# A change to a kernel

A Trainium2 kernel in raw Bass. Each change is traced through the code before it is run; then its result is given, and at the end why.

## The inputs

From the reference program:

~~~python
D_MODEL = 2048
BATCH = 1
SEQ = 256
DEPTH = 2
D_MIX = D_MODEL
ATT_GROUPS = ((128, 1), (512, 4), (2048, 16))
N_ATT_GROUPS = len(ATT_GROUPS)
ATT_WIDTH = D_MIX // 4
ATT_HEAD_DIM = 64
ATT_HEADS = ATT_WIDTH // ATT_HEAD_DIM
ATT_QKV = N_ATT_GROUPS * ATT_WIDTH
ROT_DIM = ATT_HEAD_DIM // 4
ROPE_THETA = 500000.0
ATT_BLOCK = 128
SGU_WIDTH = D_MIX // 4
SGU_GROUPS = 4
SGU_GROUP_DIM = SGU_WIDTH // SGU_GROUPS
SGU_CHUNK = 128
MLSTM_WIDTH = D_MIX - ATT_WIDTH - SGU_WIDTH
MLSTM_HEADS = 4
MLSTM_HEAD_DIM = MLSTM_WIDTH // MLSTM_HEADS
MLSTM_CHUNK = 128
CONV_WIDTH = 4
LN_EPS = 1e-5
SPLIT_SIZES = (
    ATT_QKV, ATT_QKV, ATT_QKV, ATT_WIDTH,
    SGU_WIDTH, SGU_WIDTH, SGU_WIDTH,
    MLSTM_WIDTH, MLSTM_WIDTH, MLSTM_WIDTH,
    MLSTM_WIDTH, MLSTM_WIDTH,
    MLSTM_HEADS, MLSTM_HEADS,
)
D_IN = sum(SPLIT_SIZES)
kernel_name = 'hybrid_dilated_attn_sgu_mlstm_deepnorm'
F32 = jnp.float32
_drawn_inputs = setup_inputs
def setup_inputs(seed: int = 0) -> dict:
    key = jax.random.key(seed)
    ks = jax.random.split(key, 16)
    beta = (8.0 * DEPTH) ** -0.25
    x = jax.random.normal(ks[0], (BATCH, SEQ, D_MODEL), F32)
    positions = jnp.broadcast_to(jnp.arange(SEQ, dtype=jnp.int32)[None, :], (BATCH, SEQ))
    w_in = jax.random.normal(ks[1], (DEPTH, D_MODEL, D_IN), F32) * D_MODEL ** -0.5
    sgu_ln_g = 1.0 + 0.1 * jax.random.normal(ks[2], (DEPTH, SGU_WIDTH), F32)
    sgu_ln_b = 0.1 * jax.random.normal(ks[3], (DEPTH, SGU_WIDTH), F32)
    w_spatial = jax.random.normal(ks[4], (DEPTH, SGU_GROUPS, SGU_CHUNK, SGU_CHUNK), F32) * SGU_CHUNK ** -0.5
    b_spatial = 1.0 + 0.1 * jax.random.normal(ks[5], (DEPTH, SGU_GROUPS, SGU_CHUNK), F32)
    conv_w = jax.random.normal(ks[6], (DEPTH, CONV_WIDTH, 2 * MLSTM_WIDTH), F32) * CONV_WIDTH ** -0.5
    conv_b = 0.01 * jax.random.normal(ks[7], (DEPTH, 2 * MLSTM_WIDTH), F32)
    b_igate = 0.1 * jax.random.normal(ks[8], (DEPTH, MLSTM_HEADS), F32)
    b_fgate = jnp.linspace(3.0, 6.0, MLSTM_HEADS, dtype=F32)[None, :] + 0.1 * jax.random.normal(ks[9], (DEPTH, MLSTM_HEADS), F32)
    head_norm_g = 1.0 + 0.1 * jax.random.normal(ks[10], (DEPTH, MLSTM_WIDTH), F32)
    w_out = jax.random.normal(ks[11], (DEPTH, D_MIX, D_MODEL), F32) * (D_MIX ** -0.5) * beta
    ln_g = 1.0 + 0.1 * jax.random.normal(ks[12], (DEPTH, D_MODEL), F32)
    ln_b = 0.1 * jax.random.normal(ks[13], (DEPTH, D_MODEL), F32)
    return {'x': x, 'positions': positions, 'w_in': w_in, 'sgu_ln_g': sgu_ln_g, 'sgu_ln_b': sgu_ln_b,
            'w_spatial': w_spatial, 'b_spatial': b_spatial, 'conv_w': conv_w, 'conv_b': conv_b,
            'b_igate': b_igate, 'b_fgate': b_fgate, 'head_norm_g': head_norm_g, 'w_out': w_out,
            'ln_g': ln_g, 'ln_b': ln_b}
def setup_inputs(seed=0):
    import zlib
    import numpy as np
    out = dict(_drawn_inputs(seed))
    spreads = {}
    factors = {'sgu_ln_g': 7.908,
     'sgu_ln_b': 8.0,
     'b_spatial': 5.623,
     'conv_b': 8.0,
     'b_igate': 64.0,
     'head_norm_g': 2.72}
    for name, (base, spread) in spreads.items():
        noise = np.random.default_rng([zlib.crc32(name.encode()), seed]).standard_normal(out[name].shape)
        drawn = base * np.exp(spread * noise) if base else spread * noise
        out[name] = __import__('jax').numpy.asarray(drawn.astype(out[name].dtype))
    for name, factor in factors.items():
        out[name] = (out[name] * factor).astype(out[name].dtype)
    return out
~~~

## The kernel

This version passes the check below. Parts that the changes do not touch are left out, as marked.

~~~python
from contextlib import ExitStack
import concourse.bass as bass
from concourse import mybir
F32, F32R, I32 = mybir.dt.float32, mybir.dt.float32r, mybir.dt.int32
ALU, ACT, AX = mybir.AluOpType, mybir.ActivationFunctionType, mybir.AxisListType
P = 128
DEPTH, SEQ, D = 2, 256, 2048
TT = SEQ // P
KT = D // P
BW = 512
KC = 2
CH = KT // KC
RING = 4
GROUPS, HEADS, HD = 3, 8, 64
DILATION = (1, 4, 16)
WINDOW = (128, 512, 2048)
PAIRS = HEADS // 2
ORDER = (1, 2, 0)
NCOMP = 2
RES = 4
LEN = SEQ // RES
SLOTS = TT * PAIRS
QUADRANTS = ((0, 0), (1, 0), (0, 1), (1, 1))
ROT = 8
ROPE_THETA = 500000.0
MH, MD = 4, 256
SG, SGD = 4, 128
NG = 2 * MH
EPS = 1e-5
ALPHA = (2.0 * DEPTH) ** 0.25
SCALE = HD ** -0.5
MSCALE = MD ** -0.5
# ... lines 33 to 39 stand in the diff
Q_GATES, Q_SU, Q_SV, Q_CONV, Q_MV, Q_MG1, Q_SG, Q_OUT = 13, 14, 15, 16, 20, 22, 23, 24
QBLK = 28
OUT_ORDER = (0, 1, 4, 5, 6, 7, 2, 3)
XP = D // BW
PIECES = ((0, 1), (1, 1), (0, 0), (1, 0), (2, 1), (2, 0), (3, 1), (3, 0))
UNITS = tuple((c, 1, 2) for c in range(4)) + tuple((c, 0, 1) for c in range(4)) + tuple((c, 0, TT) for c in range(4, CH))
AHEAD = (0, N_LOOP, N_OUT + XP - 1)
class Own:
    def __init__(self, eng, sem):
        self.eng, self.sem, self.n = eng, sem, 0
    def __call__(self, ins):
# ... lines 51 to 57 stand in the diff
            return ctx.enter_context(nc.sbuf_tensor(name, shape, dt))
        def sem(name):
            return ctx.enter_context(nc.semaphore(name))
        w_raw = sb("w_raw", [P, RING, KC, BW])
        w_hi = sb("w_hi", [P, RING, KC, BW], F32R)
        w_lo = sb("w_lo", [P, RING, KC, BW], F32R)
        xT_hi = sb("xT_hi", [P, KT, SEQ], F32R)
        xT_lo = sb("xT_lo", [P, KT, SEQ], F32R)
        xres = sb("xres", [P, TT, D])
        mix = sb("mix", [P, TT, D])
        store = sb("store", [P, 3, TT, BW])
        z = sb("z", [P, 2, TT, BW])
        with nc.sbuf_tensor("ahead", [P, 2, RING, KC, BW], F32R) as ahead:
# ... lines 71 to 95 left out
        ident = sb("ident", [P, P])
# ... lines 97 to 122 left out
        wspT = sb("wspT", [P, SG, P])
        sgb = sb("sgb", [P, 2, BW])
        hg = sb("hg", [P, 2, BW])
        bsp = sb("bsp", [P, SG])
# ... lines 127 to 144 stand in the diff
        gem = sb("gem", [MH, SEQ])
        gcol = sb("gcol", [P, 2, TT, MH])
        den = sb("den", [P, 2, TT, MH])
# ... lines 148 to 151 left out
        lnb_t = sb("lnb_t", [P, DEPTH, KT])
        ps = [ctx.enter_context(nc.psum_tensor(f"ps{i}", [P, BW], F32)) for i in range(8)]
        w_landed = [sem(f"w_landed{i}") for i in range(RING)]
# ... lines 155 to 159 left out
        gates_ps = sem("gates_ps")
        z_act, z_dve = sem("z_act"), sem("z_dve")
        xt_ps, xt_hi, xt_lo = sem("xt_ps"), sem("xt_hi"), sem("xt_lo")
# ... lines 163 to 171 stand in the diff
        qk_ps, qkT_act, qkT_dve = sem("qk_ps"), sem("qkT_act"), sem("qkT_dve")
        scored, masked, probs = sem("scored"), sem("masked"), sem("probs")
        pT_ps, pT_act, pT_dve = sem("pT_ps"), sem("pT_act"), sem("pT_dve")
# ... lines 175 to 177 left out
        comp_pv, comp_og_act, comp_og_dve = sem("comp_pv"), sem("comp_og_act"), sem("comp_og_dve")
        v_stored, vp_landed = sem("v_stored"), sem("vp_landed")
        perm_stored, perm_landed = sem("perm_stored"), sem("perm_landed")
# ... lines 181 to 187 stand in the diff
            sem("gelu_done"), sem("sv_stats"), sem("sv_root"), sem("sv_norm"), sem("sv_done"))
        sgu_ps, sgu_done = sem("sgu_ps"), sem("sgu_done")
        conv_ps, conv_bias, conv_done, conv_silu = (
# ... lines 191 to 197 left out
        centred, scaled, xa_hi, x_full, x_out = (
            sem("centred"), sem("scaled"), sem("xa_hi"), sem("x_full"), sem("x_out"))
        stored = sem("stored")
        def used(l, n, c):
            return (l * NBLK + n) * CH + c + 1 + 2 * RING
        def freed(l, n, c):
            return used(l, n, c - (2 * RING if n in AHEAD else RING))
        def hi_of(n, c):
            return ahead[:, 0, c] if n in AHEAD and c < RING else w_hi[:, c % RING]
        def lo_of(n, c):
            return ahead[:, 1, c] if n in AHEAD and c < RING else w_lo[:, c % RING]
        def xt_first(l):
# ... lines 210 to 215 stand in the diff
            return l * QBLK + q + 3
        spots = iter(range(96))
        def carry_dve():
            at = next(spots)
            return nc.vector.tensor_copy(carried[0:1, at:at + 1], eps[0:1, 0:1])
        def carry_pool():
            at = next(spots)
            nc.gpsimd.tensor_tensor(carried[0:1, at:at + 1], ident[0:1, 0:1], ident[0:1, 0:1], ALU.mult)
        last_out = D // BW - 1
        block = ctx.enter_context(nc.Block())
# ... lines 226 to 233 stand in the diff
                                             ).then_inc(first_landed[k], 16)
                            sp.sem_inc(w_landed[0], 16)
                            continue
                        if l == 0 and n == 0:
                            sp.dma_start(xt_raw[:, c * KC:(c + 1) * KC, :], x_t[:, c * KC:(c + 1) * KC, :]
                                         ).then_inc(xt_landed[c], 16)
                        sp.wait_ge(w_lo_done, (l * NBLK + n) * CH + (c + 1))
                        rows = order[c] * KC * P
                        sp.dma_start(w_raw[:, c % RING],
                                     w[l, rows:rows + KC * P, col:col + BW]
                                     .rearrange("(k p) n -> p k n", p=P)
# ... lines 245 to 256 stand in the diff
                    load(w_in, n, col * BW, plain)
                for i in range(D // BW):
                    load(w_out, N_OUT + i, i * BW, OUT_ORDER)
            for i, (t, c0) in enumerate(((1, 0), (1, 2 * BW), (0, 0), (0, 2 * BW))):
                sp.wait_ge(x_out, i + 1)
                c = slice(c0, c0 + 2 * BW)
                sp.dma_start(out[0, t * P:(t + 1) * P, c], xres[:, t, c]).then_inc(stored, 16)
            sp.wait_ge(stored, TT * 2 * 16)
        @block.tensor
        def _(pe):
            pe.sem_inc(w_used, 2 * RING)
            pe.wait_ge(consts, 1)
            for _ in range(16):
                pe.matmul(ps[7][:, 0:P], ident[:], ident[:], start=True, stop=True)
            for l in range(DEPTH):
                def chunks(n, q, s, c0, c1, order=tuple(range(CH)), tiles=tuple(range(TT)), done=w_used):
                    if c0 == 0:
                        pe.wait_ge(z_dve, taken_dve(l, q - 2))
                        if 2 <= q < Q_OUT + 2:
                            pe.wait_ge(z_act, taken_act(l, q - 2))
                    for c in range(c0, c1):
                        pe.wait_ge(w_lo_done, (l * NBLK + n) * CH + c + 1 + RING)
                        for k in range(KC):
                            for t in tiles:
                                for i, (a, b) in enumerate(((xT_hi, hi_of(n, c)), (xT_hi, lo_of(n, c)),
                                                            (xT_lo, hi_of(n, c)))):
                                    mm = pe.matmul(ps[2 * s + t][:], a[:, order[c] * KC + k, t * P:(t + 1) * P],
                                                   b[:, k], start=(c + k + i == 0),
                                                   stop=(c == CH - 1 and k == KC - 1 and i == 2))
                        if done is not None:
                            mm.then_inc(done, 1)
                def transposes(src, first, order, u, ready=()):
# ... lines 289 to 292 left out
                    for k in range(KC):
                        for t in range(TT):
                            at = order[u] * KC + k
                            tr = pe.transpose(ps[4 + u % 4][:, (k * TT + t) * P:(k * TT + t + 1) * P],
                                              src[:, t, at * P:(at + 1) * P], ident[:])
                    tr.then_inc(xt_ps, 1)
                def unit(l, i):
# ... lines 300 to 303 left out
                    at = 0
                    for k in range(c * KC, (c + 1) * KC):
                        for t in range(t0, t1):
                            tr = pe.transpose(ps[4 + i % 4][:, at * P:(at + 1) * P], xres[:, t, k * P:(k + 1) * P],
                                              ident[:])
                            at += 1
                    tr.then_inc(xt_ps, 1)
                def first_chunk():
                    pe.wait_ge(z_dve, taken_dve(0, -2))
                    for k in range(KC):
                        for i, (a, b) in enumerate(((xT_hi, hi_of(0, 0)), (xT_lo, hi_of(0, 0)), (xT_hi, lo_of(0, 0)))):
# ... lines 315 to 323 left out
                            else:
                                pe.wait_ge(first_lo, 2)
                                if k == 1:
                                    pe.wait_ge(w_lo_done, 1 + RING)
                            for t in range(TT):
                                mm = pe.matmul(ps[t][:], a[:, k, t * P:(t + 1) * P], b[:, k],
                                               start=(k + i == 0), stop=False)
                    mm.then_inc(w_used, 1)
# ... lines 332 to 339 left out
                if l == 0:
                    pe.sem_inc(xt_ps, CH)
# ... lines 342 to 371 left out
                for g in range(GROUPS):
# ... lines 373 to 375 left out
                    def head_transposes(which):
# ... lines 377 to 383 left out
                        for m in range(PAIRS):
                            for t in range(TT):
                                at = ((m % 2) * TT + t) * P
                                tr = pe.transpose(ps[4 + 2 * which + m // 2][:, at:at + P],
                                                  z[:, which, t, m * P:(m + 1) * P], ident[:])
                        tr.then_inc(qk_ps, 1)
                    def scores(p):
# ... lines 391 to 395 left out
                        for h in range(2):
# ... lines 397 to 399 left out
                            mm = pe.matmul(ps[4 + h][:, P:3 * P], qT[rows, p, P:2 * P], kT[rows, p, :],
                                           start=True, stop=True)
                        mm.then_inc(scored, 1)
                    def prob_transposes(p):
# ... lines 404 to 406 left out
                        for h in range(2):
                            for i in range(3):
                                tr = pe.transpose(ps[6 + h][:, i * P:(i + 1) * P],
                                                  pr[:, p % 2, h, i * P:(i + 1) * P], ident[:])
                        tr.then_inc(pT_ps, 1)
                    def values(p):
                        pe.wait_ge(pT_act, pair + p + 1)
                        pe.wait_ge(pT_dve, pair + p + 1)
                        for h in range(2):
# ... lines 416 to 421 left out
                            mm = pe.matmul(o[:, 3 * P + HD:4 * P], pT[:, h, 2 * P:3 * P], vA[:, 1, v],
                                           start=False, stop=True)
                        mm.then_inc(pv_done, 1)
                    def comp_scores():
                        pe.wait_ge(qkT_act, qk + 2)
                        pe.wait_ge(qkT_dve, qk + 2)
                        for j in range(TT):
                            for p in range(PAIRS):
                                at = (j * PAIRS + p) * LEN
                                for h, c in QUADRANTS:
                                    rows, r = slice(HD * h, HD * (h + 1)), 2 * j + c
                                    mm = pe.matmul(ps[4 + h][c * LEN:(c + 1) * LEN, at:at + LEN], qTr[rows, p, r, :],
                                                   kTr[rows, p, r, :], start=True, stop=True)
                        mm.then_inc(comp_scored, 1)
                    def comp_transposes():
                        pe.wait_ge(comp_probs, comp + 1)
                        for s in range(SLOTS):
                            tr = pe.transpose(ps[4 + s // PAIRS][:, (s % PAIRS) * P:(s % PAIRS + 1) * P],
                                              prC[:, s].rearrange("p h i -> p (h i)"), ident[:])
                            if s % PAIRS == PAIRS - 1:
                                tr.then_inc(comp_pT_ps, 1)
                    def comp_values():
# ... lines 444 to 446 left out
                        for j in range(TT):
                            for p in range(PAIRS):
                                s = j * PAIRS + p
                                for h, c in QUADRANTS:
                                    rows, cols = slice(HD * h, HD * (h + 1)), slice(c * LEN, (c + 1) * LEN)
                                    mm = pe.matmul(ps[6 + h][cols, s * HD:(s + 1) * HD], pTC[rows, s, cols],
                                                   vP[rows, 2 * j + c, p, :], start=True, stop=True)
                        mm.then_inc(comp_pv, 1)
# ... lines 455 to 477 left out
                    pe.wait_ge(z_act, taken_act(l, q0 + 2))
                    pe.wait_ge(z_dve, taken_dve(l, q0 + 2))
# ... lines 480 to 488 left out
                    chunks(n0 + 3, q0 + 3, 0, 5, 6)
                    values(2)
                    chunks(n0 + 3, q0 + 3, 0, 6, 7)
# ... lines 492 to 505 stand in the diff
                pe.wait_ge(g_act, l * 2 + 2)
                pe.wait_ge(og_dve, (l + 1) * PAIRS + 1)
                for a, row in enumerate((ga, gem)):
                    for t in range(TT):
                        at = (a * TT + t) * MH
                        tr = pe.transpose(ps[7][:, at:at + MH], row[:, t * P:(t + 1) * P], ident[0:MH, 0:MH])
                tr.then_inc(col_ps, 1)
                chunks(N_SV, Q_SV, 1, 3, CH)
                def conv_transposes(i):
                    pe.wait_ge(z_act, taken_act(l, Q_CONV + i))
                    pe.wait_ge(z_dve, taken_dve(l, Q_CONV + i))
# ... lines 517 to 520 left out
                    for m in range(4):
                        for t in range(TT):
                            at = ((m % 2) * TT + t) * P
                            tr = pe.transpose(ps[4 + m // 2][:, at:at + P],
                                              z[:, i % 2, t, m * P:(m + 1) * P], ident[:])
                    tr.then_inc(conv_ps, 1)
                chunks(N_CONV, Q_CONV, 0, 0, CH)
                for i in range(1, 4):
# ... lines 529 to 531 left out
                    if i == 1:
                        pe.wait_ge(sv_done, l + 1)
                        pe.wait_ge(wsp_done, l + 1)
                        for t in range(TT):
                            for s in range(SG):
                                mm = pe.matmul(ps[6 + t][:, s * P:(s + 1) * P], wspT[:, s, :],
                                               sv[:, t, s * SGD:(s + 1) * SGD], start=True, stop=True)
                        mm.then_inc(sgu_ps, 1)
# ... lines 540 to 543 left out
                def mlstm_scores(h):
# ... lines 545 to 547 left out
                    else:
                        pe.wait_ge(msc_done, l * MH + h - 1)
                    for cols, s, t0 in ((slice(0, SEQ), 0, 0), (slice(SEQ, 3 * P), 1, P)):
                        for d in range(2):
                            mm = pe.matmul(ps[4 + h % 2][:, cols], qkT[:, 8 + 2 * h + d, s * P:(s + 1) * P],
                                           qkT[:, 2 * h + d, t0:SEQ], start=(d == 0), stop=(d == 1))
                    mm.then_inc(msc_ps, 1)
# ... lines 555 to 559 left out
                pe.wait_ge(msc_done, (l + 1) * MH)
                for h in range(MH):
                    chunks(N_MG1, Q_MG1, 0, 1 + h, 2 + h)
                    if h == 0:
                        pe.wait_ge(z_act, taken_act(l, Q_MV + 1))
                        pe.wait_ge(z_dve, taken_dve(l, Q_MV + 1))
                        pe.wait_ge(sgu_done, l + 1)
                    if h >= 2:
                        pe.wait_ge(h_done, l * MH + h - 1)
# ... lines 569 to 571 left out
                    mm = pe.matmul(ps[o + 1][:, 0:MD + 1], scE[:, h, 2 * P:3 * P], vM[:, 1, h, :],
                                   start=False, stop=True)
                    mm.then_inc(mnum_ps, 1)
# ... lines 575 to 597 left out
        def _(act):
            own = Own(act, own_act)
            A = nc.scalar.activation
            for k in range(KC):
                act.dma_start(xt_raw[:, k, :], x_t[:, k, :]).then_inc(first_x[k], 16)
            act.dma_start(pos_i[:], positions[0].rearrange("(t p) -> p t", p=P),
                          allow_slow_non_contiguous=True).then_inc(pos_landed, 16)
            act.sem_inc(z_act, 1)
            for l in range(DEPTH):
                def split(n, c0, c1, l=l):
                    for c in range(c0, c1):
                        act.wait_ge(w_landed[c % RING], ((l * NBLK + n) * (CH // RING) + c // RING + 1) * 16)
                        act.wait_ge(w_used, freed(l, n, c))
                        A(hi_of(n, c), w_raw[:, c % RING], ACT.Copy).then_inc(w_hi_done, 1)
                def affine(l, i):
                    c, t0, t1 = UNITS[i]
                    act.wait_ge(xt_ps, xt_first(l) + i + 1)
                    for j in range(KC):
                        k, at = c * KC + j, j * (t1 - t0) * P
# ... lines 617 to 619 left out
                def operand(n, c0, first, order, u0=0, u1=CH):
                    for u in range(u0, u1):
# ... lines 622 to 624 left out
                        A(xT_hi[:, order[u] * KC:(order[u] + 1) * KC, :],
                          ps[4 + u % 4][:].rearrange("p (k t) -> p k t", k=KC), ACT.Copy).then_inc(xt_hi, 1)
                if l == 0:
                    for k in range(KC):
# ... lines 629 to 632 left out
                        f = A(hi_of(0, 0)[:, k], w_raw[:, 0, k], ACT.Copy)
                        f.then_inc(first_hi, 1) if k == 0 else f.then_inc(w_hi_done, 1)
                    for c in range(1, CH):
                        k = slice(c * KC, (c + 1) * KC)
                        act.wait_ge(xt_landed[c], 16)
                        A(xT_hi[:, k, :], xt_raw[:, k, :], ACT.Copy).then_inc(xt_hi, 1)
                        split(0, c, c + 1)
                    for i in range(XP):
                        c = slice(i * BW, (i + 1) * BW)
                        act.dma_start(xres[:, :, c], x[0, :, c].rearrange("(t p) n -> p t n", p=P)
                                      ).then_inc(x_landed[i], 16)
                else:
                    for c in range(5, CH):
                        split(0, c, c + 1)
# ... lines 647 to 654 stand in the diff
                for g in range(GROUPS):
                    n0, q0 = N_LOOP + g * 4, g * 4 + 1
                    pair, comp = l * PAIRS, l * NCOMP + g
                    qk = l * (GROUPS * 2) + g * 2
                    def take(n, s, dst):
# ... lines 660 to 663 left out
                        A(dst, src, ACT.Copy).then_inc(z_act, 1)
                    def transposed(which, dst, dst_r):
                        act.wait_ge(qk_ps, qk + which + 1)
                        src = ps[4 + 2 * which][:]
                        if g < NCOMP:
                            for m in range(2):
                                f = A(dst_r[:, m], src[:, m * SEQ:(m + 1) * SEQ].rearrange("p (i r) -> p r i", r=RES),
# ... lines 671 to 682 left out
                    def comp_output_copy():
                        act.wait_ge(comp_pv, comp + 1)
                        A(og[:].rearrange("p j (q h d) -> p (j q) h d", q=PAIRS, h=2)[:, :, 0, :],
                          ps[6][:].rearrange("p (s d) -> p s d", s=SLOTS), ACT.Copy).then_inc(comp_og_act, 1)
# ... lines 687 to 694 left out
                    def prob_copy(p):
                        act.wait_ge(pT_ps, pair + p + 1)
                        A(pT[:, 0, :], ps[6][:, 0:3 * P], ACT.Copy).then_inc(pT_act, 1)
                    def output_copy(p):
                        act.wait_ge(pv_done, pair + p + 1)
                        A(og[:, :, 2 * p * HD:(2 * p + 1) * HD],
                          ps[6][:, 3 * P:4 * P].rearrange("p (t c) -> p t c", t=TT), ACT.Copy).then_inc(og_act, 1)
                    if l and g == 1:
                        act.wait_ge(x_full, l * TT)
# ... lines 704 to 714 left out
                    if g < NCOMP:
# ... lines 716 to 723 left out
                        act.wait_ge(mdiff_done, l * GROUPS + g + 1)
# ... lines 725 to 748 left out
                    act.wait_ge(mdiff_done, l * GROUPS + g + 1)
                    A(factor[:], mdiff[:], ACT.Exp, scale=SCALE).then_inc(factor_done, 1)
                def take(n, s, dst):
                    act.wait_ge(w_used, used(l, n, -1))
                    src = ps[2 * s][:]
                    if len(dst.shape) == 3:
                        src = src.rearrange("p (h d) -> p h d", d=MD)
# ... lines 756 to 765 stand in the diff
                A(gtmp, gtmp, ACT.Ln, bias=one[0:MH, :]).then_inc(g_act, 1)
                split(N_SU, 7, 8)
                split(N_SV, 0, 1)
                act.wait_ge(g_dve, l * 2 + 2)
                act.dma_start(gmax_dram[l], gmax).then_inc(gmax_stored, 16)
                A(gem[:], gm, ACT.Exp, scale=-1.0).then_inc(g_act, 1)
                split(N_SV, 1, 2)
                act.wait_ge(gmax_stored, (l + 1) * 16)
                act.dma_start(gbc, gmax_dram[l].rearrange("h t -> (h t)").partition_broadcast(P).rearrange("p (h t) -> p h t", h=MH)
# ... lines 775 to 783 left out
                act.wait_ge(z_act, taken_act(l, Q_SV))
                act.wait_ge(z_dve, taken_dve(l, Q_SV))
# ... lines 786 to 791 left out
                for i in range(4):
# ... lines 793 to 807 left out
                    if i == 0:
                        A(mix[:, :, 0:BW], store[:, 0], ACT.Silu).then_inc(ag_silu, 1)
                    if i == 1:
                        A(mix[:, :, 2 * BW:3 * BW], mix[:, :, 2 * BW:3 * BW], ACT.Silu).then_inc(mg_silu, 1)
# ... lines 812 to 821 left out
                act.wait_ge(h_done, (l + 1) * MH)
# ... lines 823 to 825 left out
                A(mix[:, 0, 3 * BW:4 * BW], ps[0][:], ACT.Silu).then_inc(z_act, 1)
                act.wait_ge(z_dve, taken_dve(l, Q_MG1))
                A(mix[:, 1, 3 * BW:4 * BW], mix[:, 1, 3 * BW:4 * BW], ACT.Silu).then_inc(mg_silu, 1)
# ... lines 829 to 834 left out
                A(mix[:, 1, BW:2 * BW], ps[3][:], ACT.Silu).then_inc(z_act, 1)
# ... lines 836 to 842 left out
                def scale_piece(p, t):
# ... lines 844 to 846 left out
                    A(c, c, ACT.Copy, scale=rstd[:, 1, t, 0:1]).then_inc(scaled, 1)
# ... lines 848 to 874 left out
        def _(dve):
            own = Own(dve, own_dve)
            V = nc.vector
            TS, TTn, STT = V.tensor_scalar, V.tensor_tensor, V.scalar_tensor_tensor
            V.memset(eps[:], EPS)
# ... lines 880 to 889 stand in the diff
                    for c in range(c0, c1):
                        dve.wait_ge(w_hi_done, (l * NBLK + n) * CH + c + 1)
                        TTn(lo_of(n, c), w_raw[:, c % RING], hi_of(n, c).bitcast(F32),
                            ALU.subtract).then_inc(w_lo_done, 1)
                def affine(l, i):
# ... lines 895 to 898 left out
                    for j in range(KC):
                        k, at = c * KC + j, j * (t1 - t0) * P
                        f = STT(xT_lo[:, k, t0 * P:t1 * P], ps[4 + i % 4][:, at:at + (t1 - t0) * P],
                                lnb_t[:, l - 1, k:k + 1], xT_hi[:, k, t0 * P:t1 * P].bitcast(F32),
                                ALU.add, ALU.subtract)
                    f.then_inc(xt_lo, 1)
                def operand(n, c0, first, order, u0=0, u1=CH):
                    for u in range(u0, u1):
# ... lines 907 to 910 left out
                        TTn(xT_lo[:, k, :], ps[4 + u % 4][:].rearrange("p (k t) -> p k t", k=KC),
                            xT_hi[:, k, :].bitcast(F32), ALU.subtract).then_inc(xt_lo, 1)
                def take(n, s, dst):
# ... lines 914 to 919 left out
                    V.tensor_copy(dst, src).then_inc(z_dve, 1)
                if l == 0:
                    for k in range(KC):
# ... lines 923 to 932 left out
                        f = TTn(lo_of(0, 0)[:, k], w_raw[:, 0, k], hi_of(0, 0)[:, k].bitcast(F32), ALU.subtract)
                        f.then_inc(first_lo, 1) if k == 0 else f.then_inc(w_lo_done, 1)
                    for c in range(1, CH):
                        k = slice(c * KC, (c + 1) * KC)
                        dve.wait_ge(xt_hi, c + 1)
                        TTn(xT_lo[:, k, :], xt_raw[:, k, :], xT_hi[:, k, :].bitcast(F32), ALU.subtract
                            ).then_inc(xt_lo, 1)
                        split(0, c, c + 1)
                else:
                    for c in range(5, CH):
                        affine(l, c + 3)
# ... lines 944 to 951 stand in the diff
                    own(f)
                    dve.wait_ge(pos_landed, 16)
                    own(V.tensor_copy(pos_f[:], pos_i[:]))
                    for t in range(TT):
                        f = TS(ang[:, 0, t, :], freq[:], pos_f[:, t:t + 1], None, ALU.mult)
                    own(f)
                    own(TS(turns[:, 0], ang[:, 0], 0.15915494309189535, None, ALU.mult))
                    own(V.tensor_copy(turns_i[:, 0], turns[:, 0]))
                    own(V.tensor_copy(turns[:, 0], turns_i[:, 0]))
                    for part in (6.28125, 0.0019350051879882812, 3.019916050561733e-07):
                        own(STT(ang[:, 0], turns[:, 0], -part, ang[:, 0], ALU.mult, ALU.add))
                    own(TS(ang[:, 0], ang[:, 0], 3.1415925, -3.1415925, ALU.min, ALU.max))
                    own(STT(ang[:, 1], ang[:, 0], -1.0, ang[:, 0], ALU.mult, ALU.max))
                    TS(ang[:, 1], ang[:, 1], -1.0, 1.5707963267948966, ALU.mult, ALU.add).then_inc(tables, 1)
# ... lines 966 to 973 left out
                for g in range(GROUPS):
# ... lines 975 to 987 left out
                    def comp_maxima():
                        dve.wait_ge(comp_scored, comp + 1)
                        dve.wait_ge(merged, l * GROUPS + g + 1)
# ... lines 991 to 1012 left out
                    def score_maxima(p):
                        dve.wait_ge(scored, pair + p + 1)
                        if p == 0:
                            dve.wait_ge(mask_set, 1)
                            dve.wait_ge(merged, l * GROUPS + g + 1)
                        carry_dve()
                        for h in range(2):
                            for t, cols in ((0, slice(0, P)), (1, slice(P, 3 * P))):
                                f = V.tensor_tensor_reduce(
                                    pr[:, p % 2, h, cols], ps[4 + h][:, cols], mask[:, cols], 1.0, NEG,
                                    ALU.add, ALU.max, smax[:, t, 2 * p + h:2 * p + h + 1])
                        own(f)
                        if p == PAIRS - 1:
                            TTn(rmax_new[:], rmax, smax[:], ALU.max)
                        TS(nmax[:, :, 2 * p:2 * p + 2], smax[:, :, 2 * p:2 * p + 2], -SCALE, None,
                           ALU.mult).then_inc(masked, 1)
                    def prob_copy(p):
                        dve.wait_ge(pT_ps, pair + p + 1)
                        V.tensor_copy(pT[:, 1, :], ps[7][:, 0:3 * P]).then_inc(pT_dve, 1)
                    def output_copy(p):
# ... lines 1033 to 1042 stand in the diff
                        unshifted(1)
                    split(n0 + 1, 0, 4)
                    take(n0 + 1, 1, z[:, 0, 1, :])
                    split(n0 + 1, 4, 8)
# ... lines 1047 to 1057 stand in the diff
                        split(n0 + 3, 2, 4)
                        comp_sums()
                        split(n0 + 3, 4, 7)
                        comp_prob_copy()
# ... lines 1062 to 1082 left out
                    split(n0 + 4, 1, 2)
                    output_copy(2)
                    split(n0 + 4, 2, 3)
                    prob_copy(3)
# ... lines 1087 to 1102 stand in the diff
                own(STT(grow[:, 1, :], grow[:, 1, :], 0.0, gtmp, ALU.min, ALU.subtract))
                own(V.tensor_tensor_scan(gcum, grow[:, 1, :], zeros[:], 0.0, ALU.add, ALU.add))
                own(TTn(ga, grow[:, 0, :], gcum, ALU.subtract))
                own(V.tensor_tensor_scan(gmax, ga, zeros[:], NEG, ALU.max, ALU.add))
                TTn(gm, gcum, gmax, ALU.add).then_inc(g_dve, 1)
# ... lines 1108 to 1111 left out
                dve.wait_ge(col_ps, l + 1)
                own(V.tensor_copy(gcol[:], ps[7][:, 0:2 * TT * MH].rearrange("p (a t h) -> p a t h", a=2, t=TT)))
                for h in range(MH):
                    TS(decay[:, h, 0:SEQ], gbc[:, h, :], gcol[:, 0, 0, h:h + 1], 0.0, ALU.subtract, ALU.max)
                    f = TS(decay[:, h, SEQ:3 * P], gbc[:, h, P:SEQ], gcol[:, 0, 1, h:h + 1], 0.0,
                           ALU.subtract, ALU.max)
# ... lines 1118 to 1167 left out
                for h in range(MH):
                    split(n, 4 + h, 5 + h)
                    dve.wait_ge(msc_ps, l * MH + h + 1)
                    STT(scE[:, h, :], ps[4 + h % 2][:, 0:3 * P], MSCALE, decay[:, h, :],
                        ALU.mult, ALU.mult).then_inc(msc_done, 1)
                def head_output(h):
                    dve.wait_ge(mnum_ps, l * MH + h + 1)
                    def at(t):
# ... lines 1176 to 1184 left out
                    V.reciprocal(den[:, 1, :, h], den[:, 0, :, h]).then_inc(den_done, 1)
                    dve.wait_ge(den_done, l * MH + h + 1)
# ... lines 1187 to 1220 left out
                dve.wait_ge(z_act, taken_act(l, Q_SG))
                TTn(mix[:, :, BW:2 * BW], mix[:, :, BW:2 * BW], su[:], ALU.mult).then_inc(z_dve, 1)
                operand(N_OUT, RING, CH, OUT_ORDER, 4, CH)
                def residual(i, t):
                    if l == 0 and t == (1 if i == last_out else 0):
                        dve.wait_ge(x_landed[i], 16)
# ... lines 1227 to 1230 left out
                for i in range(last_out):
# ... lines 1232 to 1237 left out
                    f.then_inc(z_dve, 1)
                    dve.wait_ge(z_dve, taken_dve(l, Q_OUT + i))
# ... lines 1240 to 1243 left out
                def moments(i, t):
# ... lines 1245 to 1247 left out
                    else:
                        dve.wait_ge(w_used, used(l, N_OUT + last_out, CH - 1))
                        residual(last_out, t).then_inc(z_dve, 1)
                        dve.wait_ge(z_dve, taken_dve(l, Q_OUT + last_out))
                    own(statistics(last_out, t))
                    carry_dve()
                    V.bn_aggr(mv[:, t, 0, :], stats[:, t].rearrange("p a b -> p (a b)")).then_inc(ln_stats, 1)
# ... lines 1255 to 1260 left out
                def inverse(i, t):
                    dve.wait_ge(ln_root, l * TT + i + 1)
                    V.reciprocal(rstd[:, 1, t, 0:1], rstd[:, 0, t, 0:1]).then_inc(ln_rstd, 1)
                dve.wait_ge(ln_gain_landed, (l + 1) * 16)
                if l == DEPTH - 1:
                    dve.wait_ge(ln_bias_landed, (l + 1) * 16)
                    for i, t in enumerate((1, 0)):
# ... lines 1268 to 1273 left out
                        for c in halves:
                            STT(xres[:, t, c], xres[:, t, c], rstd[:, 1, t, 0:1], ln_bias[:, c],
                                ALU.mult, ALU.add).then_inc(x_out, 1)
# ... lines 1277 to 1301 left out
        def _(pool):
# ... lines 1303 to 1321 left out
            pool.sem_inc(merged, 1)
            pool.sem_inc(og_act, 1)
            for l in range(DEPTH):
                pool.wait_ge(w_used, used(l, N_LOOP, RING - 1))
                carry_pool()
                def load(dst, src):
                    pool.dma_start(dst, src).then_inc(params, 16)
# ... lines 1329 to 1343 left out
                for g in range(GROUPS):
                    q0 = g * 4 + 1
                    pair, comp = l * PAIRS, l * NCOMP + g
                    def rope(which):
                        pool.wait_ge(z_act, taken_act(l, q0 + which))
                        pool.wait_ge(z_dve, taken_dve(l, q0 + which))
# ... lines 1350 to 1352 left out
                        lo, hi = slice(0, ROT), slice(ROT, 2 * ROT)
# ... lines 1354 to 1362 left out
                    if g < NCOMP:
                        pool.wait_ge(z_act, taken_act(l, q0 + 2))
                        pool.wait_ge(z_dve, taken_dve(l, q0 + 2))
# ... lines 1366 to 1379 left out
                    pool.wait_ge(factor_done, l * GROUPS + g + 1)
# ... lines 1381 to 1417 left out
                pool.wait_ge(params, (l + 1) * 16 * N_PARAMS)
# ... lines 1419 to 1427 left out
                pool.wait_ge(params, (l + 1) * 16 * N_PARAMS)
# ... lines 1429 to 1436 left out
                G.tensor_tensor(mix[:, :, 0:BW], mix[:, :, 0:BW], oacc, ALU.mult).then_inc(mix_att, 1)
                pool.wait_ge(msc_done, (l + 1) * MH)
                carry_pool()
                pool.dma_start(ln_gain, row(ln_g, 0, D)).then_inc(ln_gain_landed, 16)
# ... lines 1441 to 1445 left out
                for t in range(TT):
                    v = mix[:, t, 2 * BW:4 * BW].rearrange("p (a c) -> p a c", a=2)
                    f = G.tensor_tensor(v, v, store[:, 1:3, t, :], ALU.mult)
# ... lines 1449 to 1451 left out
                pool.dma_start(ln_bias, row(ln_b, 0, D)).then_inc(ln_bias_landed, 16)
def kernel(x, positions, w_in, sgu_ln_g, sgu_ln_b, w_spatial, b_spatial, conv_w, conv_b,
           b_igate, b_fgate, head_norm_g, w_out, ln_g, ln_b):
    import numpy as np
    import concourse.bacc as bacc
    from concourse.bass_utils import run_bass_kernel_spmd
    nc = bacc.Bacc("TRN2", target_bir_lowering=False, num_devices=1)
# ... lines 1459 to 1465 stand in the diff
        "b_spatial": np.transpose(b_spatial, (0, 2, 1)),
        "conv_w": np.transpose(np.reshape(conv_w, (DEPTH, 4, KT, P)), (0, 3, 2, 1)),
        "conv_b": np.transpose(np.reshape(conv_b, (DEPTH, KT, P)), (0, 2, 1)),
        "head_g": head_norm_g, "ln_g": ln_g, "ln_b": ln_b,
        "ln_b_t": np.transpose(np.reshape(ln_b, (DEPTH, KT, P)), (2, 0, 1)),
    }
    arrays = {f"{k}_dram": np.ascontiguousarray(v) for k, v in arrays.items()}
    args = [nc.dram_tensor(k, v.shape, mybir.dt.from_np(v.dtype), kind="ExternalInput").ap()
            for k, v in arrays.items()]
    out = nc.dram_tensor("out_dram", (1, SEQ, D), F32, kind="ExternalOutput").ap()
    hybrid_layers(nc, *args, out)
    result = run_bass_kernel_spmd(nc, [arrays], core_ids=[0])
    return result.results[0]["out_dram"]
~~~

## The check

Each version is built for the chip and then run in the instruction-level simulator with its race detector on. The run must end, and the outputs must be finite and agree with the reference within bounds. A version can fail by a data race, a semaphore race, a deadlock, NaN or inf, wrong values, a read of memory that it has not written, or a refusal by the build. The simulator fills memory that was never written with NaN and refuses most reads of bytes that still belong to an earlier tile. The race detector takes semaphore waits and drains, with what follows from them, as order. Queue order serves between TensorE's matmuls and transposes, except in the row-tile case below; on another engine it does not order a compute instruction's write after an earlier compute instruction's read, whatever the distance. It also counts as data races, when nothing orders them, two engines on one PSUM bank and 32-partition quadrant, reads included; two matmuls from different row tiles of one tiling mode into one bank and quadrant; and two Pool instructions in which different Q7 cores both read or both write the same 16 partitions, the cores being counted from each operand's start partition. A wait on an engine's compute instruction covers its earlier compute instructions. Most reads of SBUF or PSUM bytes last written under another tensor's name are refused, padding included.

## Change 1, to the kernel above

~~~diff
--- before.py
+++ after.py
@@ -33,7 +33,8 @@
 NEG = -3.0e38
 N_PARAMS = 9
 AQ, AK, AV, AG, SU, SV, SGATE, MQ, MK, MV, MO, MG = 0, 3, 6, 9, 10, 11, 12, 13, 15, 17, 19, 21
-GATES = 23 * BW
+KH = D // 2
+GATE_PIECES = {(0, 1): 2, (0, 2): 2, (1, 0): 2, (1, 1): 2, (1, 2): 2, (2, 0): 2, (2, 1): 2, (2, 2): 2}
 N_LOOP = 1
 N_SU, N_SV, N_CONV, N_MV, N_MG1, N_SG, N_OUT = 13, 14, 15, 19, 21, 22, 23
 NBLK = 27
@@ -51,7 +52,7 @@
         self.n += 1
         ins.then_inc(self.sem, 1)
         self.eng.wait_ge(self.sem, self.n)
-def hybrid_layers(nc, x, x_t, positions, w_in, w_out, gate_bias, sgu_g, sgu_b, w_spatial, b_spatial,
+def hybrid_layers(nc, x, x_t, positions, w_in, gate_w, w_out, gate_bias, sgu_g, sgu_b, w_spatial, b_spatial,
                   conv_w, conv_b, head_g, ln_g, ln_b, ln_b_t, out):
     with ExitStack() as ctx:
         def sb(name, shape, dt=F32):
@@ -127,18 +128,16 @@
         cw = sb("cw", [P, KT, 4])
         cb = sb("cb", [P, KT])
         gbias = sb("gbias", [MH, 2])
-        gw_raw = sb("gw_raw", [P, KT, NG])
-        gw = sb("gw", [P, KT * 2 * NG + P], F32R)
-        gw_hi, gw_lo = (gw[:, 0:KT * 2 * NG].rearrange("p (k i g) -> p k i g", k=KT, i=2)[:, :, i, :]
-                        for i in range(2))
-        gpart = z[0:MH, 1].rearrange("p t c -> p (t c)")[:, 0:3 * SEQ].rearrange("p (i t) -> p i t", i=3)
+        gate_rows = [mix[:, 0, 0:KH], mix[:, 0, KH:D], mix[:, 1, 0:KH]]
+        gate_junk = mix[:, 1, KH:D]
+        gate_acc = sb("gate_acc", [P, TT, 2, NG])
+        gate_sum = sb("gate_sum", [P, TT, NG])
         gbc = z[:, 1].rearrange("p t (h c) -> p (t h) c", c=SEQ)
         v_dram = nc.dram_tensor("v_dram", (DEPTH, NCOMP, SEQ, BW), F32, kind="Internal").ap()
         o_dram = nc.dram_tensor("o_dram", (DEPTH, SEQ, BW), F32, kind="Internal").ap()
         stat_dram = nc.dram_tensor("stat_dram", (DEPTH, SEQ, 2 * HEADS), F32, kind="Internal").ap()
         gmax_dram = nc.dram_tensor("gmax_dram", (DEPTH, MH, SEQ), F32, kind="Internal").ap()
         xt_raw = mix[:].rearrange("p a (b t) -> p (a b) t", t=SEQ)
-        gprod = z[0:2 * NG, 0, 0, 0:SEQ]
         gtmp = z[0:MH, 0, 1, 0:SEQ]
         grow = arena[0:MH, 7680:8192].rearrange("p (a t) -> p a t", a=2)
         gcum, ga, gmax, gm = (conv_y[0:MH, i // 2, i % 2, :] for i in range(4))
@@ -163,9 +162,9 @@
         x_landed = [sem(f"x_landed{i}") for i in range(XP)]
         xt_landed = [sem(f"xt_landed{c}") for c in range(CH)]
         pos_landed = sem("pos_landed")
-        gw_landed, params = sem("gw_landed"), sem("params")
+        params = sem("params")
         ln_gain_landed, ln_bias_landed, lnb_t_landed = sem("ln_gain_landed"), sem("ln_bias_landed"), sem("lnb_t_landed")
-        gw_hi_done, gw_lo_done = sem("gw_hi_done"), sem("gw_lo_done")
+        gate_landed, gate_used, gates_summed = [sem(f"gate_landed{i}") for i in range(3)], sem("gate_used"), sem("gates_summed")
         consts, tables = sem("consts"), sem("tables")
         own_dve, own_pool, own_act = sem("own_dve"), sem("own_pool"), sem("own_act")
         mask_set, roped = sem("mask_set"), sem("roped")
@@ -181,7 +180,7 @@
         mdiff_done, factor_done, merged = sem("mdiff_done"), sem("factor_done"), sem("merged")
         rinv_done = sem("rinv_done")
         wsp_done = sem("wsp_done")
-        g_act, g_dve, gpart_landed, col_ps = sem("g_act"), sem("g_dve"), sem("gpart_landed"), sem("col_ps")
+        g_act, g_dve, col_ps = sem("g_act"), sem("g_dve"), sem("col_ps")
         gmax_stored, gbc_landed = sem("gmax_stored"), sem("gbc_landed")
         decay_dve, decay_act, decay_done = sem("decay_dve"), sem("decay_act"), sem("decay_done")
         gelu_done, sv_stats, sv_root, sv_norm, sv_done = (
@@ -210,6 +209,12 @@
             return 0 if l == 0 else CH + CH + (l - 1) * (len(UNITS) + CH)
         def mix_first(l):
             return xt_first(l) + (len(UNITS) if l else CH)
+        def gate_piece(l, i):
+            at = l * 2 * NG + i
+            return at, at % 3, at // 3 + 1
+        def pieces(g, j):
+            first = sum(n for at, n in GATE_PIECES.items() if at < (g, j))
+            return range(first, first + GATE_PIECES.get((g, j), 0))
         def taken_act(l, q):
             return l * Q_OUT + q + 2
         def taken_dve(l, q):
@@ -226,8 +231,15 @@
         @block.sync
         def _(sp):
             for l in range(DEPTH):
-                def load(w, n, col, order):
+                def load(w, n, col, order, gate=()):
                     for c in range(CH):
+                        if c == RING:
+                            for i in gate:
+                                at, buf, turn = gate_piece(l, i)
+                                if at >= 3:
+                                    sp.wait_ge(gate_used, at - 2)
+                                sp.dma_start(gate_rows[buf], gate_w[l, i // 2, i % 2 * KH:(i % 2 + 1) * KH]
+                                             .partition_broadcast(P)).then_inc(gate_landed[buf], 16)
                         if l == 0 and n == 0 and c == 0:
                             for k in range(KC):
                                 sp.dma_start(w_raw[:, 0, k], w[l, k * P:(k + 1) * P, col:col + BW]
@@ -245,12 +257,10 @@
                                      ).then_inc(w_landed[c % RING], 16)
                 plain = tuple(range(CH))
                 load(w_in, 0, AG * BW, plain)
-                sp.wait_ge(gw_lo_done, l + 1)
-                sp.dma_start(gw_raw[:], w_in[l, :, GATES:GATES + NG]
-                             .rearrange("(k p) n -> p k n", p=P)).then_inc(gw_landed, 16)
                 for g in range(GROUPS):
                     for j, col in enumerate((AQ, AK, AV, MO)):
-                        load(w_in, N_LOOP + g * 4 + j, (g if col == MO else ORDER[g]) * BW + col * BW, plain)
+                        load(w_in, N_LOOP + g * 4 + j, (g if col == MO else ORDER[g]) * BW + col * BW, plain,
+                             pieces(g, j))
                 for n, col in ((N_SU, SU), (N_SV, SV), (N_CONV, MQ), (N_CONV + 1, MQ + 1),
                                (N_CONV + 2, MK), (N_CONV + 3, MK + 1), (N_MV, MV), (N_MV + 1, MV + 1),
                                (N_MG1, MG + 1), (N_SG, SGATE)):
@@ -492,14 +502,14 @@
                     prob_transposes(3)
                     chunks(n0 + 3, q0 + 3, 0, 7, 8)
                     values(3)
-                pe.wait_ge(gw_lo_done, l + 2)
+                pe.wait_ge(gates_summed, l + 1)
                 pe.wait_ge(z_act, taken_act(l, Q_GATES - 2))
                 pe.wait_ge(z_dve, taken_dve(l, Q_GATES - 2))
-                for k in range(KT):
-                    for i, a in enumerate((xT_hi, xT_lo)):
-                        mm = pe.matmul(ps[2][:, 0:SEQ], gw[:, k * 2 * NG:k * 2 * NG + P], a[:, k],
-                                       start=(k + i == 0), stop=(k == KT - 1 and i == 1))
-                mm.then_inc(gates_ps, 1)
+                for i in range(2):
+                    for tt in range(TT):
+                        tr = pe.transpose(ps[2][0:MH, (i * TT + tt) * P:(i * TT + tt + 1) * P],
+                                          gate_sum[:, tt, i * MH:(i + 1) * MH], ident[:])
+                tr.then_inc(gates_ps, 1)
                 chunks(N_SU, Q_SU, 0, 0, CH)
                 chunks(N_SV, Q_SV, 1, 0, 3)
                 pe.wait_ge(g_dve, l * 2 + 2)
@@ -647,8 +657,6 @@
                         affine(l, c + 3)
                     affine(l, len(UNITS) - 1)
                 split(N_LOOP, 0, RING)
-                act.wait_ge(gw_landed, (l + 1) * 16)
-                A(gw_hi[:], gw_raw[:], ACT.Copy).then_inc(gw_hi_done, 1)
                 if l == 0:
                     act.wait_ge(tables, 1)
                     A(sincos[:], ang[:], ACT.Sin).then_inc(tables, 1)
@@ -756,10 +764,7 @@
                     A(dst, src, ACT.Copy).then_inc(z_act, 1)
                 take(N_SU, 0, mix[:, 0, 2 * BW:3 * BW])
                 act.wait_ge(gates_ps, l + 1)
-                A(gprod, ps[2][0:2 * NG, 0:SEQ], ACT.Copy).then_inc(z_act, 1)
-                act.wait_ge(z_act, taken_act(l, Q_GATES))
-                for i in range(3):
-                    act.dma_start(gpart[:, i], z[(i + 1) * MH:(i + 2) * MH, 0, 0, 0:SEQ]).then_inc(gpart_landed, 16)
+                act.sem_inc(z_act, 1)
                 split(N_SU, 4, 7)
                 act.wait_ge(g_dve, l * 2 + 1)
                 own(A(gtmp, gtmp, ACT.Exp, scale=-1.0))
@@ -880,10 +885,8 @@
             V.memset(zeros[:], 0.0)
             V.memset(one[:], 1.0)
             V.memset(ones[:], 1.0)
-            V.memset(gw[:].bitcast(F32), 0.0)
             dve.sem_inc(w_lo_done, RING)
             dve.sem_inc(z_dve, 2)
-            dve.sem_inc(gw_lo_done, 1)
             dve.sem_inc(og_dve, 1)
             for l in range(DEPTH):
                 def split(n, c0, c1, l=l):
@@ -944,8 +947,6 @@
                         split(0, c, c + 1)
                     affine(l, len(UNITS) - 1)
                 split(N_LOOP, 0, RING)
-                dve.wait_ge(gw_hi_done, l + 1)
-                TTn(gw_lo[:], gw_raw[:], gw_hi[:].bitcast(F32), ALU.subtract).then_inc(gw_lo_done, 1)
                 if l == 0:
                     for r in range(ROT):
                         f = V.memset(freq[:, r:r + 1], float(ROPE_THETA ** (-r / ROT)))
@@ -1033,10 +1034,30 @@
                         dve.wait_ge(pv_done, pair + p + 1)
                         V.tensor_copy(og[:, :, (2 * p + 1) * HD:(2 * p + 2) * HD],
                                       ps[7][:, 3 * P:4 * P].rearrange("p (t c) -> p t c", t=TT)).then_inc(og_dve, 1)
+                    def gate_sums(j):
+                        for i in pieces(g, j):
+                            at, buf, turn = gate_piece(l, i)
+                            half = i % 2
+                            dve.wait_ge(gate_landed[buf], turn * 16)
+                            if l == 0 and i == 0:
+                                for s in range(XP):
+                                    dve.wait_ge(x_landed[s], 16)
+                            if l and i == 0:
+                                dve.wait_ge(x_full, l * TT)
+                            carry_dve()
+                            for tt in range(TT):
+                                f = V.tensor_tensor_reduce(
+                                    gate_junk, xres[:, tt, half * KH:(half + 1) * KH], gate_rows[buf], 1.0, 0.0,
+                                    ALU.mult, ALU.add, gate_acc[:, tt, half, i // 2:i // 2 + 1])
+                                if tt == 0:
+                                    own(f)
+                            f.then_inc(gate_used, 1)
+                            dve.wait_ge(gate_used, at + 1)
                     def unshifted(t):
                         TTn(xres[:, t, :], xres[:, t, :], ln_bias, ALU.add).then_inc(x_full, 1)
                     take(n0, 0, store[:, g, 1, :])
                     split(n0, 4, 8)
+                    gate_sums(0)
                     if l and g == 0:
                         dve.wait_ge(scaled, l * len(PIECES))
                         dve.wait_ge(ln_bias_landed, l * 16)
@@ -1047,11 +1068,16 @@
                     if l and g == 0:
                         unshifted(0)
                     transposed(0, qT, qTr)
+                    gate_sums(1)
                     split(n0 + 2, 0, 4)
                     take(n0 + 2, 0, z[:, 1, 1, :])
+                    gate_sums(2)
                     split(n0 + 2, 4, 8)
                     transposed(1, kT, kTr)
                     split(n0 + 3, 0, 2)
+                    if g == GROUPS - 1:
+                        dve.wait_ge(gate_used, (l + 1) * 2 * NG)
+                        TTn(gate_sum[:], gate_acc[:, :, 0, :], gate_acc[:, :, 1, :], ALU.add).then_inc(gates_summed, 1)
                     if g < NCOMP:
                         comp_maxima()
                         take(n0 + 3, 1, vS[:, 1])
@@ -1087,16 +1113,16 @@
                     split(n0 + 4, 3, 4)
                     output_copy(3)
                 take(N_SU, 0, mix[:, 1, 2 * BW:3 * BW])
-                carry_dve().then_inc(z_dve, 1)
+                dve.wait_ge(params, (l + 1) * 16 * N_PARAMS)
+                dve.wait_ge(gates_ps, l + 1)
+                carry_dve()
+                for a in range(2):
+                    f = TS(grow[:, a, :], ps[2][0:MH, a * SEQ:(a + 1) * SEQ], gbias[:, a:a + 1], None, ALU.add)
+                f.then_inc(z_dve, 1)
                 dve.wait_ge(merged, (l + 1) * GROUPS + 1)
                 V.reciprocal(rinv[:], rsum).then_inc(rinv_done, 1)
                 split(N_SU, 4, 6)
-                dve.wait_ge(params, (l + 1) * 16 * N_PARAMS)
-                dve.wait_ge(gpart_landed, (l + 1) * 3 * 16)
-                carry_dve()
-                for a, (hi, lo) in enumerate(((gprod[0:MH], gpart[:, 1]), (gpart[:, 0], gpart[:, 2]))):
-                    f = STT(grow[:, a, :], hi, gbias[:, a:a + 1], lo, ALU.add, ALU.add)
-                own(f)
+                dve.wait_ge(z_dve, taken_dve(l, Q_GATES))
                 STT(gtmp, grow[:, 1, :], -1.0, grow[:, 1, :], ALU.mult, ALU.max).then_inc(g_dve, 1)
                 split(N_SU, 6, 8)
                 dve.wait_ge(g_act, l * 2 + 1)
@@ -1459,7 +1485,8 @@
     arrays = {
         "x": x,
         "x_t": np.transpose(np.reshape(x, (SEQ, KT, P)), (2, 1, 0)),
-        "positions": positions, "w_in": w_in, "w_out": w_out,
+        "positions": positions, "w_in": w_in,
+        "gate_w": np.transpose(w_in[:, :, 23 * BW:], (0, 2, 1)), "w_out": w_out,
         "gate_bias": np.stack([b_igate, b_fgate], axis=2),
         "sgu_g": sgu_ln_g, "sgu_b": sgu_ln_b,
         "w_spatial": np.transpose(w_spatial, (0, 3, 1, 2)),
~~~

### Trace

1. The diff in order.
 - Constants: `GATES` goes; `KH` = 1024 and `GATE_PIECES` come (8 keys, 2 pieces each).
 - Signature and arrays: new input `gate_w`.
 - Buffers: `gw_raw`, `gw`, `gpart`, `gprod` go. `gate_rows` (3) and `gate_junk` are quarters of `mix`; `gate_acc` and `gate_sum` are new.
 - Semaphores: `gw_*` and `gpart_landed` go; `gate_landed[3]`, `gate_used`, `gates_summed` come.
 - SP: row pieces are loaded at `c == RING`.
 - PE: 32 matmuls become 4 transposes into `ps[2]`.
 - ACT: the copy into `gprod` and three DMAs become `act.sem_inc(z_act, 1)`.
 - DVE: `gate_sums`, the sum into `gate_sum`, and an earlier write of `grow` straight from `ps[2]`.

2. Space and shapes. Removed: 512 + 1536 = 2048 bytes per partition. Added: 128 + 64. The input width is 23·512 + 8 = 11784, so `w_in[:, :, 23 * BW:]` has 8 columns, transposed to [2, 8, 2048]. Piece i takes row `i // 2`, half `i % 2`: 1024 values broadcast to 128 partitions, as wide as `gate_rows[buf]` and as the slice of `xres`. For i = 15 that is row 7, half 1. Every cell of `gate_acc` is written once per layer. Shapes agree.

3. Does the first row DMA overwrite `xt_raw`, which is `mix`? Pieces 0 and 1 are issued in block 2 after the wait for c = 3: `w_lo_done` at 2·8 + 4 = 20. Four are preset, so 16 splits of DVE are complete, blocks 0 and 1. Those follow DVE's reads of `xt_raw`, and each waits for `w_hi_done`, later on ACT's queue than ACT's reads. In layer 1 the same wait lies after the operand work that waited for PE's transposes of `mix`. Ordered.

4. Ring of three. Piece 3 waits `gate_used` ≥ 1, which piece 0 gives; piece 15 waits ≥ 13, piece 12; layer 1's piece 0 is number 16 and waits ≥ 14, number 13, also buffer 1. Each buffer has its own landing semaphore, and DVE has waited for the earlier turn before its slot is refilled. No increments of two DMAs mix there.

5. Can SP and DVE block each other? For g = 0, pieces 2 and 3 are issued in block 3 at c = 4; piece 3 needs piece 0, which DVE does in `gate_sums(1)` before `split(n0 + 2, 0, 4)`. `gate_sums(2)` comes after that split and before chunks 4 to 8, so SP has reached the issue. For g = 2, pieces 14 and 15 need 12 and 13 counts, given by `gate_sums(1)`. No cycle.

6. The reductions. `own(f)` waits after tt = 0, and `dve.wait_ge(gate_used, at + 1)` after tt = 1, so the two writes of `gate_junk` are ordered, as is the read of `gate_acc` by the sum. In layer 0 all `x_landed` are awaited. In layer 1 both `unshifted` calls precede the first nonempty call, `gate_sums(1)`, and `x_full` ≥ 2 covers them. Values are the layer's input.

7. `carry_dve()` draws on `iter(range(96))`, now with 32 more draws and two fewer. The total of earlier draws lies partly in lines left out; it cannot be formed, and no verdict rests on it.

8. Who reuses `mix` next? ACT's `take(N_SU, 0, mix[:, 0, 2 * BW:3 * BW])` overwrites part of `gate_rows[1]` after `w_used` for block 12. PE's block 12 needs DVE splits that lie after `gate_sums(2)` of g = 2. Ordered.

9. PE gates. `gate_sum[:, tt, i * MH:(i + 1) * MH]` is [128, 4], and the output [4, 128] goes to columns 0–127, 128–255, 256–383, 384–511 of `ps[2]`: one bank, fp32. DVE reads halves of 256 with `gbias[:, a:a + 1]`. Four partitions on both sides. The next `gate_sum` write follows DVE's wait on `gates_ps`. Legal and written.

10. `grow` is now written before `dve.wait_ge(merged, (l + 1) * GROUPS + 1)`; before, it came after. It is `arena[0:MH, 7680:8192]`. Whether Pool's last merge reads those bytes stands in lines left out. Suspicion open, not used as a finding.

11. DVE's count: `take` gives `z_dve` for q = 12 and the second `TS` gives q = 13; both are datapath instructions, so N_SV's wait for q = 13 means that `ps[2]` has been read. The old DVE code likewise used an instruction (`carry_dve().then_inc(z_dve, 1)`).

12. ACT's count, the counterpart. The lines are `A(dst, src, ACT.Copy).then_inc(z_act, 1)` for q = 12, `act.wait_ge(gates_ps, l + 1)`, `act.sem_inc(z_act, 1)` for q = 13. For l = 0, `taken_act(0, 12)` = 14 and `taken_act(0, 13)` = 15. Before the copy completes z_act is 13. Is the bare increment held until the copy completes? The Trainium skill's PSUM page says that sequencer-only instructions, semaphore operations among them, wait only for earlier ones to be dispatched, not completed. The old line put the increment on a second ACTIVATE in the strict FIFO.

13. Can `gates_ps` close it? The copy starts when `w_used` shows block 12 done. PE then waits `gates_summed`, `taken_act(l, Q_GATES - 2)` = 13 and the DVE twin, all independent of this copy, runs four short transposes and raises `gates_ps`. None of these waits on the q = 12 copy. So the increment can take z_act from 13 to 14 while the copy still reads `ps[0]`.

14. Consequence. PE's `chunks(N_SU, Q_SU, 0, 0, CH)` has q = 14 and waits `z_act` ≥ `taken_act(l, 12)` = 14. Either the copy or the bare increment can meet it. With the latter, the matmul with `start` into `ps[0]` runs beside ACT's read of the same bank. DVE's own wait covers only `ps[1]`. No printed line orders the two increments.

15. Weighing. The row ring, aliases and arithmetic hold. The fault found is the wait for 14, met by two unordered increments; a PSUM conflict on `ps[0]` would follow from it, so the semaphore race ranks first. The remaining doubt is whether the bare increment is treated as completing behind the ACTIVATE. The forecast is a semaphore race on `z_act`.

Verdict before the run: it fails with a semaphore race (chance of passing: 35 in 100).

### Result

The version failed with a semaphore race.

~~~text
SemaphoreRace: PE (I-2723) waits for semaphore $115 z_act >= 14, which can be met by Activation (I-8212) (incremented it to 14) and also by Activation (I-8214) (incremented it to 15): on hardware the wait may pass after either.
~~~

## Trying a fix

Steps 12 to 14 found this fault. In layer 0 the copy I-8212 raises z_act to 14; I-8214, `act.sem_inc(z_act, 1)`, raises it to 15, unheld by that copy. PE I-2723 waits for 14. A wait by ACT on its copy must separate them.

~~~diff
--- before.py
+++ after.py
@@ -765,4 +765,5 @@
                 take(N_SU, 0, mix[:, 0, 2 * BW:3 * BW])
                 act.wait_ge(gates_ps, l + 1)
+                act.wait_ge(z_act, taken_act(l, Q_GATES - 1))
                 act.sem_inc(z_act, 1)
                 split(N_SU, 4, 7)
~~~

`taken_act(l, Q_GATES - 1)` is 14 in layer 0, exactly the copy's count, so the bare increment now follows the increment that PE counts. The copy needs only block 12, which precedes `gates_ps` on PE, so no cycle arises. No count or space changes. The remaining risk is a fault hidden so far, above all step 10: `grow` is now written before DVE's wait on `merged`, and the other uses of that arena range are left out. Chance of passing: 70 in 100.

The patched version passed the check.

The pass confirms that a wait by ACT on its own copy is enough for this check; the patched version was not run on a chip. Such a wait is not the only way, as the "must" of the try has it: the old code kept the order by putting the second increment on a later ACTIVATE. The patch cures the fault and keeps the whole change. ACT gives up running on past its unfinished copy. The `gates_ps` wait stays in front of the increment, although the copy out of `ps[2]` that it once guarded is gone. The left-out `arena` uses, flagged in the forecast, raised no objection.

## Why change 1 failed

The deciding rule is the message's: a wait must not be satisfiable by two unordered increments. An increment that the wait does not count is safe when it is ordered after the increments that the wait counts, or after the wait itself; here it was ordered after neither. Before the change, the `gprod` ACTIVATE carried the second increment and kept that order. A chip could be harmed as well: PE's write to `ps[0]` could meet ACT's read, a PSUM collision by the Trainium skill's PSUM page (not run).

The trace in hindsight. The forecast of the first run was right, by the true cause. Steps 12 to 14 decided it, and they hold.

This statement of step 5 is false: "14 and 15 need 12 and 13 counts, given by `gate_sums(1)`". For g = 2, `pieces(2, 0)` is 10 and 11, so in layer 0 count 12 comes from piece 11 in `gate_sums(0)`; only count 13, from piece 12, comes from `gate_sums(1)`. The conclusion of no cycle stands.

Steps 7 and 10 left questions open over left-out lines. The patched version keeps those draws and the early `grow` write, and the check objects to neither. The doubt in step 15, whether the bare increment counts as ordered behind the ACTIVATE, is settled by the message: it does not.

To carry over. When an engine instruction that carried a semaphore increment is replaced by a bare `sem_inc`, check that the bare increment is still ordered after the increments that the affected wait counts, for example by the engine's wait on its earlier in-flight instruction, or after the affected wait itself; a wait on another engine's unrelated progress gives neither order.
